# A change to a kernel

A Trainium2 kernel in raw Bass. Each change is traced through the code before it is run; then its result is given, and at the end why.

## The inputs

From the reference program:

~~~python
D_MODEL = 1024
BATCH = 1
SEQ = 128
DEPTH = 1
DEC_BATCH = 1
DEC_SEQ = 512
PAST_LEN = 128
GRID_W = 64
D_RNN = D_MODEL
RNN_HEADS = 16
RNN_BLOCK = D_RNN // RNN_HEADS
RG_CONV_W = 4
RG_C = 8.0
D_CONV = D_MODEL
CONV_K = 31
N_EXPERTS = 16
EC_CAPACITY = 2
D_FF_E = 2 * D_MODEL
D_IN = D_RNN + 2 * D_CONV + 2 * D_MODEL
EPS = 1e-6
kernel_name = 'hybrid_rglru_conformer_ecmoe_diffusion_step'
_drawn_inputs = setup_inputs
def setup_inputs(seed: int = 0) -> dict:
    key = jax.random.key(seed)
    ks = jax.random.split(key, 32)
    f32 = jnp.float32
    nrm = lambda k, shape, s: jax.random.normal(k, shape, f32) * s
    u = jax.random.uniform(ks[12], (DEPTH, 2, D_RNN), f32, minval=0.9, maxval=0.999)
    a0 = u ** (1.0 / RG_C)
    lam = jnp.log(a0) - jnp.log1p(-a0)
    return {
        'x_prompt': nrm(ks[0], (BATCH, SEQ, D_MODEL), 1.0),
        'x_sample': nrm(ks[1], (DEC_BATCH, DEC_SEQ, D_MODEL), 1.0),
        'state_rglru': nrm(ks[2], (DEC_BATCH, DEPTH, 2, D_RNN), 0.5),
        'c': nrm(ks[3], (DEC_BATCH, D_MODEL), 1.0),
        'c_ctx': nrm(ks[4], (D_MODEL,), 1.0),
        'norm1_g': 1.0 + nrm(ks[5], (DEPTH, D_MODEL), 0.02),
        'norm2_g': 1.0 + nrm(ks[6], (DEPTH, D_MODEL), 0.02),
        'w_mod': nrm(ks[7], (DEPTH, D_MODEL, 6 * D_MODEL), 0.5 * D_MODEL ** -0.5),
        'b_mod': nrm(ks[8], (DEPTH, 6 * D_MODEL), 0.01),
        'w_in': nrm(ks[9], (DEPTH, D_MODEL, D_IN), D_MODEL ** -0.5),
        'rnn_conv_w': nrm(ks[10], (DEPTH, RG_CONV_W, D_RNN), RG_CONV_W ** -0.5),
        'rnn_conv_b': nrm(ks[11], (DEPTH, D_RNN), 0.01),
        'rnn_gate_w': nrm(ks[13], (DEPTH, 2, 2, RNN_HEADS, RNN_BLOCK, RNN_BLOCK), RNN_BLOCK ** -0.5),
        'rnn_gate_b': nrm(ks[14], (DEPTH, 2, 2, D_RNN), 0.01),
        'rnn_lambda': lam,
        'w_rnn_out': nrm(ks[15], (DEPTH, D_RNN, D_MODEL), D_RNN ** -0.5),
        'conv_dw_w': nrm(ks[16], (DEPTH, CONV_K, D_CONV), CONV_K ** -0.5),
        'conv_dw_b': nrm(ks[17], (DEPTH, D_CONV), 0.01),
        'conv_ln_g': 1.0 + nrm(ks[18], (DEPTH, D_CONV), 0.02),
        'conv_ln_b': nrm(ks[19], (DEPTH, D_CONV), 0.01),
        'w_conv_out': nrm(ks[20], (DEPTH, D_CONV, D_MODEL), D_CONV ** -0.5),
        'w_out': nrm(ks[21], (DEPTH, D_MODEL, D_MODEL), D_MODEL ** -0.5),
        'w_router': nrm(ks[22], (DEPTH, D_MODEL, N_EXPERTS), D_MODEL ** -0.5),
        'w_e1': nrm(ks[23], (DEPTH, N_EXPERTS, D_MODEL, D_FF_E), D_MODEL ** -0.5),
        'w_e3': nrm(ks[24], (DEPTH, N_EXPERTS, D_MODEL, D_FF_E), D_MODEL ** -0.5),
        'w_e2': nrm(ks[25], (DEPTH, N_EXPERTS, D_FF_E, D_MODEL), D_FF_E ** -0.5),
        'final_norm_g': 1.0 + nrm(ks[26], (D_MODEL,), 0.02),
    }
def setup_inputs(seed=0):
    import zlib
    import numpy as np
    out = dict(_drawn_inputs(seed))
    spreads = {}
    factors = {'norm1_g': 5.482,
     'norm2_g': 8.0,
     'rnn_gate_b': 8.0,
     'conv_dw_b': 8.0,
     'conv_ln_g': 8.0,
     'conv_ln_b': 8.0,
     'final_norm_g': 2.781}
    for name, (base, spread) in spreads.items():
        noise = np.random.default_rng([zlib.crc32(name.encode()), seed]).standard_normal(out[name].shape)
        drawn = base * np.exp(spread * noise) if base else spread * noise
        out[name] = __import__('jax').numpy.asarray(drawn.astype(out[name].dtype))
    for name, factor in factors.items():
        out[name] = (out[name] * factor).astype(out[name].dtype)
    return out
~~~

## The kernel

This version passes the check below. Parts that the changes do not touch are left out, as marked.

~~~python
from contextlib import ExitStack
import concourse.bass as bass
from concourse import mybir
P = 128
D = 1024
KD = D // P
NP, NS = 128, 512
N = NP + NS
NT = N // P
HALF = N // 2
GRID_W = 64
GRID_H = NS // GRID_W
TAPS4 = 4
TAPS31 = 31
MID = TAPS31 // 2
E = 16
FF = 2 * D
KF = FF // P
CAP_P = 2 * NP // E
CAP_S = 2 * NS // E
CAP = CAP_S + CAP_P
DIN = 5 * D
EPS = 1e-6
RG_C = 8.0
S0 = NP + 3
LX = 644
LXP = LX + TAPS4
ALU = mybir.AluOpType
ACT = mybir.ActivationFunctionType
AX = mybir.AxisListType
F32 = mybir.dt.float32
F32R = mybir.dt.float32r
U32 = mybir.dt.uint32
C_BMOD, C_N1, C_N2, C_C, C_CTX, C_LNG, C_LNB, C_TAB = 0, 48, 56, 64, 72, 80, 88, 96
G_STATE, G_RCB, G_CDB, G_RCW, G_GB, G_LAM, G_CDW, G_NLAM = 0, 2, 3, 4, 8, 12, 14, 45
NG = 47
NCOLS = C_TAB + 8 * NG
SLOT = 4096
NSLOT = 6
WA_OFF = 0
TEMPS = 2 * SLOT
MOE_SLOTS = [2, 3, 0, 1, 4, 5]
class Steps:
    def __init__(self, eng, sem):
        self.eng, self.sem, self.n = eng, sem, 0
    def did(self, ins):
        ins.then_inc(self.sem, 1)
        self.n += 1
    def wait(self, back=0):
        if self.n > back:
            self.eng.wait_ge(self.sem, self.n - back)
    def restart(self):
        self.wait()
        self.eng.sem_clear(self.sem)
        self.n = 0
def conv_ranges():
    prompt, sample = [], []
    for k in range(TAPS31):
        s = k - MID
        if s:
            a, b = max(0, -s), min(NP, NP - s)
            prompt.append((k, a, b, s))
        if s and abs(s) < GRID_H:
            a, b = max(0, -s) * GRID_W, (GRID_H - max(0, s)) * GRID_W
            sample.append((k, NP + a, NP + b, s * GRID_W))
    out = []
    while prompt or sample:
        out += [c.pop(0) for c in (prompt, sample) if c]
    return out
def trunk_layer(nc, a):
# ... lines 71 to 73 left out
    w_mod = a["w_mod"][0].rearrange("(k p) c -> p k c", p=P)
# ... lines 75 to 80 left out
    w_e2 = a["w_e2"][0].rearrange("e (k p) f -> e p k f", p=P)
    w_e2_rows = a["w_e2"][0].rearrange("e (q k p) f -> p (e q) k f", k=4, p=P)
    gate_w = a["rnn_gate_w"][0].rearrange("a g h i j -> i (a g) h j")
    mod_rows = nc.dram_tensor("mod_rows", [2, 6 * D], F32, kind="Internal").ap()
    xn_dram = nc.dram_tensor("xn_dram", [N, D], F32, kind="Internal").ap()
    acc_dram = nc.dram_tensor("acc_dram", [N, D], F32, kind="Internal").ap()
    with ExitStack() as ctx:
        place = {}
        def sb(name, shape, dt=F32):
            place[name] = -(-nc.sbuf_base // 32) * 32
            return ctx.enter_context(nc.sbuf_tensor(name, shape, dt))
        def rounded(name, under, at, *shape):
            return nc.alloc_sbuf_tensor_at(name, [P, *shape], F32R, offset=place[under] + 4 * at)
        def sem(name):
            return ctx.enter_context(nc.semaphore(name))
        ring = sb("ring", [P, NSLOT * SLOT])
        uT = sb("uT", [P, KD, N])
        xr = sb("xr", [P, NT, D])
        ya = sb("ya", [P, KD, N])
# ... lines 100 to 103 left out
        cols = sb("cols", [P, NCOLS])
        cur = sb("cur", [P, NG, 2])
        modc = sb("modc", [P, 48, 2])
        a1 = sb("a1", [P, KD, 2])
        a2 = sb("a2", [P, KD, 2])
        ident = sb("ident", [P, P])
        ones = sb("ones", [P, P])
        vecs = sb("vecs", [P, 4, P])
        silu_c = sb("silu_c", [P, KD, 2])
        sp = sb("sp", [P, 5, 16])
        last = sb("last", [P, 2, KD])
        last_t = sb("last_t", [16, P])
        wr = sb("wr", [P, KD, E])
        rstat = sb("rstat", [P, 4, NT])
# ... lines 118 to 127 left out
        ps = ctx.enter_context(nc.psum_tensor("ps", [P, 8, 512], F32))
        def flat(t):
            return t[:, :, :].rearrange("p a b -> p (a b)")
        ya_f, cu_f = flat(ya), flat(cu)
        def slot(s, n=1):
            return ring[:, s * SLOT:(s + n) * SLOT]
        def temps(at, *shape):
            n = 1
            for s in shape:
                n *= s
            v = ring[:, TEMPS + at:TEMPS + at + n]
            names = "abcd"[:len(shape)]
            if len(shape) == 1:
                return v
            return v.rearrange(f"p ({' '.join(names)}) -> p {' '.join(names)}",
                               **dict(zip(names[1:], shape[1:])))
# ... lines 144 to 156 left out
        merged = temps(2 * SLOT, NT, D)
        xn2 = merged
        xn1 = cu_f.rearrange("p (t d) -> p t d", t=NT)
        mod_row = ya_f[0:2, 0:2 * D]
        mT = uT
        vT = uT
        g1b = cu_f[:, 0:2 * D].rearrange("p (s d) -> p s d", s=2)
        bias1 = cu_f[:, 2 * D:3 * D]
        bias2 = cu_f[:, 3 * D:4 * D]
        prod = cu_f[:, 4 * D:5 * D].rearrange("p (b c) -> p b c", b=2)
        g2b = ya_f[0:CAP, 0:D]
        xe = ya_f[0:CAP, D:2 * D]
        ye = ya_f[0:CAP, 2 * D:3 * D]
# ... lines 170 to 178 left out
        vec_loaded = sem("vec_loaded")
        x_loaded = sem("x_loaded")
        wr_loaded = sem("wr_loaded")
        consts_ready = sem("consts_ready")
        cols_turned = sem("cols_turned")
        cols_ready = sem("cols_ready")
        silu_ready = sem("silu_ready")
        exp_lam_ready = sem("exp_lam_ready")
        decay_ready = sem("decay_ready")
        mod_loaded = [sem(f"mod_loaded{s}") for s in range(4)]
        mod_used = [sem(f"mod_used{s}") for s in range(4)]
        mod_row_ready = sem("mod_row_ready")
        mod_row_stored = sem("mod_row_stored")
        mod_turned = sem("mod_turned")
        modc_ready = sem("modc_ready")
        a12_ready = sem("a12_ready")
# ... lines 195 to 198 left out
        xn1_ready = sem("xn1_ready")
        xt_turned = sem("xt_turned")
        ut_sample = sem("ut_sample")
        ut_prompt = sem("ut_prompt")
# ... lines 203 to 238 left out
        mt_turned = sem("mt_turned")
        mt_sample = sem("mt_sample")
        mt_prompt = sem("mt_prompt")
        rows_loaded = sem("rows_loaded")
# ... lines 243 to 288 left out
        dve_step = sem("dve_step")
# ... lines 290 to 292 left out
        def wa(kind):
            return ring[:, WA_OFF + 2048 * kind:WA_OFF + 2048 * (kind + 1)].rearrange("p (k c) -> p k c", k=KD)
        def wb(p, m):
            at = 2 * p * SLOT + 2048 * m
            return ring[:, at:at + 2048].rearrange("p (k c) -> p k c", k=KD)
        def sg_ab(g):
            return flat(sg)[:, 512 * g:512 * g + 512].rearrange("p (m c) -> p m c", m=2)
        def chunk_source(e, m):
            if m < 8:
                w = (w_e1, w_e3)[m // 2 % 2]
                return w[e, :, 4 * (m % 2):4 * (m % 2) + 4, (m // 4) * D:(m // 4 + 1) * D]
            return w_e2[e, :, 4 * (m - 8):4 * (m - 8) + 4, :]
        def chunk(m):
            return slot(MOE_SLOTS[m % NSLOT]).rearrange("p (k c) -> p k c", k=4)
        def w_lo(m):
            return ring_lo[:, MOE_SLOTS[m % NSLOT], :, :]
        def units(i, m, half=1):
            return i * 24 + (2 * m + half + 1)
        def product_done(eng, i, m):
            eng.wait_ge(unit_used, units(i, m))
        @block.sync
        def _(eng):
            def load_mod(i, s):
                eng.dma_start(slot(s).rearrange("p (k c) -> p k c", k=2),
                              w_mod[:, 2 * s:2 * s + 2, bass.ds(i * (2 * D), 2 * D)]).then_inc(mod_loaded[s], 16)
            def load_a(i, kind):
                eng.dma_start(wa(kind), w_in[:, :, bass.ds(i * 256 + kind * D, 256)]).then_inc(wa_loaded[kind], 16)
            def load_gates(i):
                for t in range(2):
                    for half in range(2):
                        eng.dma_start(gw[64 * half:64 * half + 64, t, :, 64 * half:64 * half + 64],
                                      gate_w[:, :, bass.ds(i * 4 + (2 * t + half), 1), :].rearrange("i g h j -> i g (h j)"))\
                            .then_inc(gw_loaded, 16)
            for s in range(4):
                load_mod(0, s)
            with eng.Fori(0, 2) as i:
                for s in range(4):
                    eng.wait_ge(mod_used[s], i + 1)
                    load_mod(i + 1, s)
            eng.wait_ge(mod_used[0], 3)
            eng.wait_ge(mod_used[1], 3)
            for kind in range(3):
                load_a(0, kind)
            eng.wait_ge(consts_ready, 4)
# ... lines 337 to 345 left out
            def load_b(i, p):
                at = i * 512 + p * 256
                for m, (w, off) in enumerate(((w_in, 3 * D), (w_in, 4 * D), (w_ro, 0), (w_co, 0))):
                    eng.dma_start(wb(p, m), w[:, :, bass.ds(at + off, 256)]).then_inc(wb_loaded[p], 16)
# ... lines 350 to 361 left out
                    .then_inc(wc_loaded[h], 16)
            eng.wait_ge(pab_done, 4 * NT)
            eng.wait_ge(mod_row_stored, 16 * 3)
            for s in range(2):
                eng.dma_start(g1b[:, s, :], mod_rows[s:s + 1, 2 * D:3 * D].broadcast_to([P, D])).then_inc(rows_loaded, 16)
            eng.dma_start(bias1, a["b_mod"][0:1, 2 * D:3 * D].broadcast_to([P, D])).then_inc(rows_loaded, 16)
            eng.dma_start(bias2, a["b_mod"][0:1, 5 * D:6 * D].broadcast_to([P, D])).then_inc(rows_loaded, 16)
            eng.dma_start(g2b[0:CAP_S, :], mod_rows[1:2, 5 * D:6 * D].broadcast_to([CAP_S, D])).then_inc(rows_loaded, 16)
            eng.dma_start(g2b[CAP_S:CAP, :], mod_rows[0:1, 5 * D:6 * D].broadcast_to([CAP_P, D])).then_inc(rows_loaded, 16)
            def load_chunk(e, m):
                eng.dma_start(chunk(m), chunk_source(e, m)).then_inc(w_loaded[MOE_SLOTS[m % NSLOT]], 16)
            load_chunk(0, 0)
# ... lines 374 to 406 left out
        def _(eng):
            step = Steps(eng, pool_step)
            step.did(eng.memset(ident[:, :], 0.0))
            step.wait()
            eng.affine_select(out=ident[:, :], in_=ident[:, :], compare_op=ALU.not_equal, fill=1.0,
                              base=0, pattern=[[-1, P]], channel_multiplier=1).then_inc(consts_ready, 1)
            eng.memset(ones[:, :], 1.0).then_inc(consts_ready, 1)
            eng.memset(xpad[:, :, :], 0.0).then_inc(consts_ready, 1)
            eng.memset(gw[:, :, :, :], 0.0).then_inc(consts_ready, 1)
            with eng.Fori(0, 3) as i:
                eng.wait_ge(mod_row_ready, i + 1)
                eng.dma_start(mod_rows[:, bass.ds(i * (2 * D), 2 * D)], mod_row).then_inc(mod_row_stored, 16)
            with eng.Fori(0, 4) as i:
                for n in range(4):
                    t, d = n // 2, n % 2
                    eng.wait_ge(gate_sig, i * 8 + (2 * n + 2))
                    eng.wait_ge(xc_ready, i * 2 + (t + 1))
                    eng.tensor_tensor(lr_i[:, t, d, :], lr_i[:, t, d, :], xc[:, t, :], ALU.mult).then_inc(ix_ready, 1)
                for t in range(2):
                    eng.wait_ge(conv_done, i * 2 + (t + 1))
                    eng.tensor_copy(cu[:, bass.ds(i * 2 + t, 1), :], cv[:, t:t + 1, :]).then_inc(cv_copied, 1)
            def gather(col):
                step.did(eng.tensor_copy(idx_g[:, :], idx_t[:, bass.ds(col, 1)]))
                step.wait()
                eng.indirect_dma_start(out=xe, out_offset=None, in_=xn_dram,
                                       in_offset=bass.IndirectOffsetOnAxis(ap=idx_g[:, 0:1], axis=0))\
                    .then_inc(xe_loaded, 16)
            eng.wait_ge(idx_ready, 3)
            eng.wait_ge(rows_stored, 16 * 2 * NT)
            gather(0)
            step.restart()
            with eng.Fori(0, E) as i:
                eng.wait_ge(xe_turned, i + 1)
                eng.wait_ge(xe_loaded, i * 16 + 16)
                gather(i + 1)
                step.did(eng.tensor_copy(idx_s[:, :], idx_t[:, bass.ds(i, 1)]))
                step.wait()
                eng.wait_ge(ye_ready, i + 1)
                eng.indirect_dma_start(out=acc_dram, out_offset=bass.IndirectOffsetOnAxis(ap=idx_s[:, 0:1], axis=0),
                                       in_=ye, in_offset=None, compute_op=ALU.add).then_inc(scattered, 16)
                step.restart()
                eng.wait_ge(scattered, i * 16 + 16)
        @block.scalar
        def _(eng):
            def vec_in(rows, tile, src):
                n = src.shape[0]
                eng.dma_start(vecs[rows:rows + n, tile, :], src).then_inc(vec_loaded, 16)
            def rows_of(v):
                return v.rearrange("(r p) -> r p", p=P)
            vec_in(C_C, 0, rows_of(a["c"][0]))
            vec_in(C_CTX, 0, rows_of(a["c_ctx"]))
            vec_in(C_BMOD, 0, rows_of(a["b_mod"][0]))
            vec_in(C_N1, 0, rows_of(a["norm1_g"][0]))
            vec_in(C_N2, 0, rows_of(a["norm2_g"][0]))
# ... lines 461 to 472 left out
                eng.dma_start(xr[:, t, :], x_prompt if t == 0 else x_sample[t - 1]).then_inc(x_loaded, 16)
            eng.dma_start(wr[:, :, :], w_router).then_inc(wr_loaded, 16)
            step = Steps(eng, act_step)
            eng.wait_ge(cols_ready, 1)
            for s, c in enumerate((C_CTX, C_C)):
                eng.activation(silu_c[:, :, s], cols[:, c:c + KD], ACT.Silu).then_inc(silu_ready, 1)
            lam = cols[:, C_TAB + 8 * G_LAM:C_TAB + 8 * G_LAM + 16]
            step.did(eng.activation(sp[:, 0, :], lam, ACT.Abs))
            step.wait()
            eng.activation(sp[:, 1, :], sp[:, 0, :], ACT.Exp, scale=-1.0).then_inc(exp_lam_ready, 1)
            eng.wait_ge(x_loaded, 16 * NT)
            for t in range(NT):
                if t:
                    eng.wait_ge(ssq_ready, t)
                eng.activation(xn1[:, t, :], xr[:, t, :], ACT.Square, accum_out=rstat[:, 0, t:t + 1]).then_inc(ssq_ready, 1)
            eng.wait_ge(ms_ready, 1)
            eng.activation(rstat[:, 2, :], rstat[:, 1, :], ACT.Sqrt).then_inc(root_ready, 1)
            eng.wait_ge(r_ready, 1)
            for t in range(NT):
                eng.activation(xn1[:, t, :], xr[:, t, :], ACT.Copy, scale=rstat[:, 3, t:t + 1]).then_inc(xn1_ready, 1)
            eng.wait_ge(a12_ready, 2)
            for k in range(KD):
                eng.wait_ge(xt_turned, k + 1)
                eng.activation(uT[:, k, 0:NP], ps[:, 2 * (k % 4) + 1, 0:NP], ACT.Identity,
                               scale=a1[:, k, 0:1], bias=modc[:, k, 0:1]).then_inc(ut_prompt, 1)
            step.restart()
            eng.wait_ge(consts_ready, 4)
            with eng.Fori(0, 4) as i:
                for t in range(2):
# ... lines 502 to 577 left out
            def hi_piece(i, m, free):
                eng.wait_ge(w_loaded[MOE_SLOTS[m % NSLOT]], i * 32 + 16 * (m // NSLOT + 1))
                for half in range(2):
                    if free is not None:
                        eng.wait_ge(unit_used, units(*free, half))
                    eng.activation(w_hi[m % 2][:, 2 * half:2 * half + 2, :], chunk(m)[:, 2 * half:2 * half + 2, :],
                                   ACT.Copy).then_inc(unit_hi, 1)
            def hi_xe(n):
                eng.wait_ge(xe_modulated, n)
                eng.activation(xe_hi[:, :, :], xeT[:, :, :], ACT.Copy).then_inc(xe_hi_ready, 1)
            def swish(i, half):
                product_done(eng, i, 4 * half + 1)
                eng.activation(hs[:, half * D:(half + 1) * D].rearrange("c (b f) -> c b f", b=2), ps[0:CAP, 0:2, :],
                               ACT.Silu).then_inc(h1_silu, 1)
            def hi_h(i, half):
                eng.wait_ge(h_turned, i * 2 + (half + 1))
                eng.activation(h_hi[:, 8 * half:8 * half + 8, :].rearrange("p (b k) c -> p b (k c)", b=2),
                               ps[:, 6:8, 0:4 * CAP], ACT.Copy).then_inc(h_hi_ready, 1)
# ... lines 596 to 622 left out
        @block.vector
        def _(eng):
            step = Steps(eng, dve_step)
            eng.wait_ge(cols_turned, 1)
            eng.tensor_copy(cols[:, 0:C_TAB + 8 * G_NLAM], ps[:, 0, 0:C_TAB + 8 * G_NLAM]).then_inc(cols_ready, 1)
            lam = cols[:, C_TAB + 8 * G_LAM:C_TAB + 8 * G_LAM + 16]
            nlam = cols[:, C_TAB + 8 * G_NLAM:C_TAB + 8 * G_NLAM + 16]
            z, s, s2, poly = sp[:, 1, :], sp[:, 2, :], sp[:, 3, :], sp[:, 4, :]
# ... lines 631 to 650 left out
            step.wait()
            step.did(eng.tensor_scalar(lam, s, RG_C, None, ALU.mult))
            eng.tensor_scalar(nlam, s, -RG_C, None, ALU.mult).then_inc(decay_ready, 1)
            def inverse_root(ssq_sem, n, ms_sem, root_sem, t0, t1):
                eng.wait_ge(ssq_sem, n)
                eng.tensor_scalar(rstat[:, 1, t0:t1], rstat[:, 0, t0:t1], 1.0 / D, EPS, ALU.mult, ALU.add).then_inc(ms_sem, 1)
            inverse_root(ssq_ready, NT, ms_ready, root_ready, 0, NT)
            eng.wait_ge(root_ready, 1)
            eng.reciprocal(rstat[:, 3, :], rstat[:, 2, :]).then_inc(r_ready, 1)
            with eng.Fori(0, 3) as i:
                eng.wait_ge(mod_used[3], i + 1)
                eng.tensor_copy(mod_row.rearrange("s (b c) -> s b c", b=4), ps[0:2, 1:5, :]).then_inc(mod_row_ready, 1)
                eng.wait_ge(mod_turned, i + 1)
                src = ps[:, 5, 0:32].rearrange("p (j s) -> p j s", s=2)
                bias = cols[:, bass.ds(i * 16, 16)].rearrange("p (j o) -> p j o", o=1)
                for h in range(2):
                    ins = eng.tensor_tensor(modc[:, bass.ds(i * 16, 16), h:h + 1], src[:, :, h:h + 1], bias, ALU.add)
                ins.then_inc(modc_ready, 1)
                eng.wait_ge(mod_row_stored, i * 16 + 16)
            eng.wait_ge(modc_ready, 3)
            for n, (dst, v, c) in enumerate(((a1, 1, C_N1), (a2, 4, C_N2))):
                for s in range(2):
                    ins = eng.scalar_tensor_tensor(out=dst[:, :, s], in0=modc[:, v * KD:v * KD + KD, s], scalar=1.0,
                                                   in1=cols[:, c:c + KD], op0=ALU.add, op1=ALU.mult)
                    if s == 0:
                        step.did(ins)
                ins.then_inc(a12_ready, 1)
            eng.wait_ge(a12_ready, 2)
            for k in range(KD):
                eng.wait_ge(xt_turned, k + 1)
                eng.tensor_scalar(uT[:, k, NP:N], ps[:, 2 * (k % 4), :], a1[:, k, 1:2], modc[:, k, 1:2], ALU.mult, ALU.add)\
                    .then_inc(ut_sample, 1)
            eng.wait_ge(decay_ready, 1)
            table = cols[:, C_TAB:NCOLS].rearrange("p (g c) -> p g c", c=KD)
            ranges = conv_ranges()
            step.restart()
            with eng.Fori(0, 4) as i:
# ... lines 688 to 776 left out
            for k in range(KD):
                eng.wait_ge(mt_turned, k + 1)
                eng.tensor_copy(mT[:, k, NP:N], ps[:, 2 * (k % 4), :]).then_inc(mt_sample, 1)
            eng.wait_ge(rows_loaded, 16 * 6)
            for s in range(2):
                step.did(eng.tensor_tensor(g1b[:, s, :], g1b[:, s, :], bias1, ALU.add))
            eng.tensor_tensor(g2b, g2b, bias2[0:CAP, :], ALU.add).then_inc(rows_ready, 1)
# ... lines 784 to 839 left out
            def modulate_xe():
                for k in range(KD):
                    b, c = 6 + k // 4, CAP * (k % 4)
                    for s, lo, hi in ((1, 0, CAP_S), (0, CAP_S, CAP)):
                        ins = eng.tensor_scalar(xeT[:, k, lo:hi], ps[:, b, c + lo:c + hi], a2[:, k, s:s + 1],
                                                modc[:, 24 + k, s:s + 1], ALU.mult, ALU.add)
                ins.then_inc(xe_modulated, 1)
            def split_piece(i, m):
                for half in range(2):
                    w = chunk(m)[:, 2 * half:2 * half + 2, :]
                    eng.wait_ge(unit_hi, units(i, m, half))
                    eng.tensor_tensor(w_lo(m)[:, 2 * half:2 * half + 2, :], w,
                                      w_hi[m % 2][:, 2 * half:2 * half + 2, :].bitcast(F32), ALU.subtract)\
                        .then_inc(unit_split, 1)
            def split_xe(n):
                eng.wait_ge(xe_turned, n)
                modulate_xe()
                eng.wait_ge(xe_hi_ready, n)
                eng.tensor_tensor(xe_lo[:, :, :], xeT[:, :, :], xe_hi[:, :, :].bitcast(F32), ALU.subtract).then_inc(xeT_ready, 1)
            def hidden(i, half):
                eng.wait_ge(h1_silu, i * 2 + (half + 1))
                product_done(eng, i, 4 * half + 3)
                v = hs[:, half * D:(half + 1) * D].rearrange("c (b f) -> c b f", b=2)
                eng.tensor_tensor(v, v, ps[0:CAP, 2:4, :], ALU.mult).then_inc(h_ready, 1)
            def split_h(i, half):
                eng.wait_ge(h_hi_ready, i * 2 + (half + 1))
                hi, lo = (x[:, 8 * half:8 * half + 8, :].rearrange("p (b k) c -> p b (k c)", b=2) for x in (h_hi, h_lo))
                eng.tensor_tensor(lo, ps[:, 6:8, 0:4 * CAP], hi.bitcast(F32), ALU.subtract).then_inc(hT_ready, 1)
            def output(i):
                product_done(eng, i, 11)
                gate = gate_t[:, E - 1:E] if i is E - 1 else gate_t[:, bass.ds(i, 1)]
                eng.scalar_tensor_tensor(out=ye.rearrange("c (b f) -> c b f", b=2), in0=ps[0:CAP, 4:6, :], scalar=gate,
                                         in1=g2b.rearrange("c (b f) -> c b f", b=2), op0=ALU.mult, op1=ALU.mult)\
                    .then_inc(ye_ready, 1)
# ... lines 874 to 903 left out
        @block.tensor
        def _(eng):
            eng.wait_ge(consts_ready, 4)
            eng.wait_ge(vec_loaded, 16 * 15)
            for tile, rows, to in ((0, P, 0), (1, 80, P), (2, P, 208), (3, 8 * TAPS31 - P, 336)):
                ins = eng.transpose(ps[:, 0, to:to + rows], vecs[0:rows, tile, :], ident[0:rows, 0:rows])
            ins.then_inc(cols_turned, 1)
            eng.wait_ge(silu_ready, 2)
            with eng.Fori(0, 3) as i:
                for s in range(4):
                    eng.wait_ge(mod_loaded[s], i * 16 + 16)
                    w = slot(s).rearrange("p (k c) -> p k c", k=2)
                    for kk in range(2):
                        k = 2 * s + kk
                        for b in range(4):
                            ins = eng.matmul(ps[0:2, 1 + b, :], silu_c[:, k, :], w[:, kk, 512 * b:512 * b + 512],
                                             start=k == 0, stop=k == KD - 1)
                    ins.then_inc(mod_used[s], 1)
                eng.wait_ge(mod_row_ready, i + 1)
                for j in range(16):
                    ins = eng.matmul(ps[:, 5, 2 * j:2 * j + 2], mod_row[:, P * j:P * j + P], ident[0:2, 0:2], start=True, stop=True)
                ins.then_inc(mod_turned, 1)
            eng.wait_ge(modc_ready, 3)
            def turn_rows(rows, wait_rows, done, emptied):
                for k in range(KD):
                    if k >= 4:
                        for e in emptied:
                            eng.wait_ge(e, k - 3)
                    for t in range(NT):
                        if wait_rows is not None and k == 0:
                            eng.wait_ge(wait_rows, t + 1)
                        b = 2 * (k % 4) + (t == 0)
                        c = 0 if t == 0 else P * (t - 1)
                        ins = eng.transpose(ps[:, b, c:c + P], rows[:, t, P * k:P * k + P], ident[:, :])
                    ins.then_inc(done, 1)
            turn_rows(xn1, xn1_ready, xt_turned, (ut_sample, ut_prompt))
            eng.wait_ge(ut_sample, KD)
            eng.wait_ge(ut_prompt, KD)
            with eng.Fori(0, 4) as i:
                for n, (kind, t, done) in enumerate(((0, 0, xr_done), (0, 1, xr_done), (1, 0, xv_done), (2, 0, xg_done),
                                                     (1, 1, xv_done), (2, 1, xg_done))):
                    if t == 0:
# ... lines 946 to 984 left out
            with eng.Fori(0, 2) as i:
                for s in range(2 * NT):
# ... lines 987 to 991 left out
                    for m, (x, done) in enumerate(((uT, None), (uT, gab_done), (ya, None), (cu, pab_done))):
# ... lines 993 to 995 left out
                        if done is not None:
                            ins.then_inc(done, 1)
                eng.wait_ge(merged_ready, i * (2 * NT) + 2 * NT)
            turn_rows(merged, None, mt_turned, (mt_sample, mt_prompt))
            eng.wait_ge(mt_sample, KD)
            eng.wait_ge(mt_prompt, KD)
            for t in range(NT):
# ... lines 1003 to 1044 left out
            def turn_xe(n):
                eng.wait_ge(xe_loaded, n * 16)
                for k in range(KD):
                    ins = eng.transpose(ps[:, 6 + k // 4, CAP * (k % 4):CAP * (k % 4) + CAP], xe[:, P * k:P * k + P],
                                        ident[0:CAP, 0:CAP])
                ins.then_inc(xe_turned, 1)
            def turn_h(half):
                for k in range(8):
                    ins = eng.transpose(ps[:, 6 + k // 4, CAP * (k % 4):CAP * (k % 4) + CAP],
                                        hs[:, (8 * half + k) * P:(8 * half + k + 1) * P], ident[0:CAP, 0:CAP])
                ins.then_inc(h_turned, 1)
# ... lines 1056 to 1069 left out
                def token_product(m, bank):
                    for part in range(2):
                        rows_times(m + part, bank, xe_hi, xe_lo, 4 * part, part == 0, part == 1)
                def hidden_product(m):
                    rows_times(m, 4, h_hi, h_lo, 4 * (m - 8), m == 8, m == 11)
# ... lines 1075 to 1090 left out
_INS = ["x_prompt", "x_sample", "state_rglru", "c", "c_ctx", "norm1_g", "norm2_g", "w_mod", "b_mod", "w_in",
        "rnn_conv_w", "rnn_conv_b", "rnn_gate_w", "rnn_gate_b", "rnn_lambda", "w_rnn_out", "conv_dw_w", "conv_dw_b",
        "conv_ln_g", "conv_ln_b", "w_conv_out", "w_out", "w_router", "w_e1", "w_e3", "w_e2", "final_norm_g"]
_OUTS = [("y_prompt", (1, NP, D)), ("y_sample", (1, NS, D)), ("new_state", (1, 1, 2, D))]
def kernel(**inputs):
# ... lines 1096 to 1100 left out
    for name in _INS:
        x = np.ascontiguousarray(inputs[name])
        arrays[f"in_{name}"] = x
        args[name] = nc.dram_tensor(f"in_{name}", x.shape, mybir.dt.from_np(x.dtype), kind="ExternalInput").ap()
    for name, shape in _OUTS:
        args[name] = nc.dram_tensor(f"out_{name}", shape, F32, kind="ExternalOutput").ap()
# ... lines 1107 to 1110 left out
~~~

## The check

Each version is built for the chip and then run in the instruction-level simulator with its race detector on. The run must end, and the outputs must be finite and agree with the reference within bounds. A version can fail by a data race, a semaphore race, a deadlock, NaN or inf, wrong values, a read of memory that it has not written, or a refusal by the build. The simulator fills memory that was never written with NaN and refuses most reads of bytes that still belong to an earlier tile. The race detector takes semaphore waits and drains, with what follows from them, as order. Queue order serves between TensorE's matmuls and transposes, except in the row-tile case below; on another engine it does not order a compute instruction's write after an earlier compute instruction's read, whatever the distance. It also counts as data races, when nothing orders them, two engines on one PSUM bank and 32-partition quadrant, reads included; two matmuls from different row tiles of one tiling mode into one bank and quadrant; and two Pool instructions in which different Q7 cores both read or both write the same 16 partitions, the cores being counted from each operand's start partition. A wait on an engine's compute instruction covers its earlier compute instructions. Most reads of SBUF or PSUM bytes last written under another tensor's name are refused, padding included.

## Change 1, to the kernel above

~~~diff
--- before.py
+++ after.py
@@ -31,7 +31,7 @@
 F32 = mybir.dt.float32
 F32R = mybir.dt.float32r
 U32 = mybir.dt.uint32
-C_BMOD, C_N1, C_N2, C_C, C_CTX, C_LNG, C_LNB, C_TAB = 0, 48, 56, 64, 72, 80, 88, 96
+C_BMOD, C_N1, C_N2, C_LNG, C_LNB, C_TAB = 0, 48, 56, 64, 72, 80
 G_STATE, G_RCB, G_CDB, G_RCW, G_GB, G_LAM, G_CDW, G_NLAM = 0, 2, 3, 4, 8, 12, 14, 45
 NG = 47
 NCOLS = C_TAB + 8 * NG
@@ -81,7 +81,7 @@
     w_e2 = a["w_e2"][0].rearrange("e (k p) f -> e p k f", p=P)
     w_e2_rows = a["w_e2"][0].rearrange("e (q k p) f -> p (e q) k f", k=4, p=P)
     gate_w = a["rnn_gate_w"][0].rearrange("a g h i j -> i (a g) h j")
-    mod_rows = nc.dram_tensor("mod_rows", [2, 6 * D], F32, kind="Internal").ap()
+    mod_rows = nc.dram_tensor("mod_rows", [4, 6 * D], F32, kind="Internal").ap()
     xn_dram = nc.dram_tensor("xn_dram", [N, D], F32, kind="Internal").ap()
     acc_dram = nc.dram_tensor("acc_dram", [N, D], F32, kind="Internal").ap()
     with ExitStack() as ctx:
@@ -109,7 +109,9 @@
         ident = sb("ident", [P, P])
         ones = sb("ones", [P, P])
         vecs = sb("vecs", [P, 4, P])
-        silu_c = sb("silu_c", [P, KD, 2])
+        c_rows = sb("c_rows", [2 * KD, P])
+        silu_c = sb("silu_c", [P, 2, KD])
+        silu_parts = sb("silu_parts", [P, KD, 4], F32R)
         sp = sb("sp", [P, 5, 16])
         last = sb("last", [P, 2, KD])
         last_t = sb("last_t", [16, P])
@@ -157,12 +159,16 @@
         merged = temps(2 * SLOT, NT, D)
         xn2 = merged
         xn1 = cu_f.rearrange("p (t d) -> p t d", t=NT)
-        mod_row = ya_f[0:2, 0:2 * D]
+        mod_row = ya_f[0:4, 0:2 * D]
+        mod_lo = rounded("mod_lo", "ring", 0, 4, 2, 2 * D)
+        mod_hi = rounded("mod_hi", "ring", 4 * SLOT, 2, 2, 2 * D)
         mT = uT
         vT = uT
         g1b = cu_f[:, 0:2 * D].rearrange("p (s d) -> p s d", s=2)
         bias1 = cu_f[:, 2 * D:3 * D]
         bias2 = cu_f[:, 3 * D:4 * D]
+        g1b_lo = ya_f[:, D:3 * D].rearrange("p (s d) -> p s d", s=2)
+        g2b_lo = ya_f[0:CAP, 3 * D:4 * D]
         prod = cu_f[:, 4 * D:5 * D].rearrange("p (b c) -> p b c", b=2)
         g2b = ya_f[0:CAP, 0:D]
         xe = ya_f[0:CAP, D:2 * D]
@@ -182,11 +188,16 @@
         consts_ready = sem("consts_ready")
         cols_turned = sem("cols_turned")
         cols_ready = sem("cols_ready")
+        c_loaded = sem("c_loaded")
+        c_turned = sem("c_turned")
         silu_ready = sem("silu_ready")
+        silu_split = sem("silu_split")
         exp_lam_ready = sem("exp_lam_ready")
         decay_ready = sem("decay_ready")
         mod_loaded = [sem(f"mod_loaded{s}") for s in range(4)]
-        mod_used = [sem(f"mod_used{s}") for s in range(4)]
+        mod_hi_ready = sem("mod_hi_ready")
+        mod_split = sem("mod_split")
+        mod_used = sem("mod_used")
         mod_row_ready = sem("mod_row_ready")
         mod_row_stored = sem("mod_row_stored")
         mod_turned = sem("mod_turned")
@@ -312,9 +323,10 @@
             eng.wait_ge(unit_used, units(i, m))
         @block.sync
         def _(eng):
-            def load_mod(i, s):
+            def load_mod(n):
+                i, s = n // 4, n % 4
                 eng.dma_start(slot(s).rearrange("p (k c) -> p k c", k=2),
-                              w_mod[:, 2 * s:2 * s + 2, bass.ds(i * (2 * D), 2 * D)]).then_inc(mod_loaded[s], 16)
+                              w_mod[:, 2 * s:2 * s + 2, i * (2 * D):(i + 1) * (2 * D)]).then_inc(mod_loaded[s], 16)
             def load_a(i, kind):
                 eng.dma_start(wa(kind), w_in[:, :, bass.ds(i * 256 + kind * D, 256)]).then_inc(wa_loaded[kind], 16)
             def load_gates(i):
@@ -323,14 +335,11 @@
                         eng.dma_start(gw[64 * half:64 * half + 64, t, :, 64 * half:64 * half + 64],
                                       gate_w[:, :, bass.ds(i * 4 + (2 * t + half), 1), :].rearrange("i g h j -> i g (h j)"))\
                             .then_inc(gw_loaded, 16)
-            for s in range(4):
-                load_mod(0, s)
-            with eng.Fori(0, 2) as i:
-                for s in range(4):
-                    eng.wait_ge(mod_used[s], i + 1)
-                    load_mod(i + 1, s)
-            eng.wait_ge(mod_used[0], 3)
-            eng.wait_ge(mod_used[1], 3)
+            for n in range(12):
+                if n >= 4:
+                    eng.wait_ge(mod_used, 2 * (n - 4) + 2)
+                load_mod(n)
+            eng.wait_ge(mod_used, 2 * 9 + 2)
             for kind in range(3):
                 load_a(0, kind)
             eng.wait_ge(consts_ready, 4)
@@ -362,12 +371,16 @@
                     .then_inc(wc_loaded[h], 16)
             eng.wait_ge(pab_done, 4 * NT)
             eng.wait_ge(mod_row_stored, 16 * 3)
-            for s in range(2):
-                eng.dma_start(g1b[:, s, :], mod_rows[s:s + 1, 2 * D:3 * D].broadcast_to([P, D])).then_inc(rows_loaded, 16)
+            for g, first in ((g1b, 0), (g1b_lo, 2)):
+                for s in range(2):
+                    eng.dma_start(g[:, s, :], mod_rows[first + s:first + s + 1, 2 * D:3 * D].broadcast_to([P, D]))\
+                        .then_inc(rows_loaded, 16)
             eng.dma_start(bias1, a["b_mod"][0:1, 2 * D:3 * D].broadcast_to([P, D])).then_inc(rows_loaded, 16)
             eng.dma_start(bias2, a["b_mod"][0:1, 5 * D:6 * D].broadcast_to([P, D])).then_inc(rows_loaded, 16)
-            eng.dma_start(g2b[0:CAP_S, :], mod_rows[1:2, 5 * D:6 * D].broadcast_to([CAP_S, D])).then_inc(rows_loaded, 16)
-            eng.dma_start(g2b[CAP_S:CAP, :], mod_rows[0:1, 5 * D:6 * D].broadcast_to([CAP_P, D])).then_inc(rows_loaded, 16)
+            for g, first in ((g2b, 0), (g2b_lo, 2)):
+                for s, lo, hi in ((1, 0, CAP_S), (0, CAP_S, CAP)):
+                    eng.dma_start(g[lo:hi, :], mod_rows[first + s:first + s + 1, 5 * D:6 * D].broadcast_to([hi - lo, D]))\
+                        .then_inc(rows_loaded, 16)
             def load_chunk(e, m):
                 eng.dma_start(chunk(m), chunk_source(e, m)).then_inc(w_loaded[MOE_SLOTS[m % NSLOT]], 16)
             load_chunk(0, 0)
@@ -413,9 +426,9 @@
             eng.memset(ones[:, :], 1.0).then_inc(consts_ready, 1)
             eng.memset(xpad[:, :, :], 0.0).then_inc(consts_ready, 1)
             eng.memset(gw[:, :, :, :], 0.0).then_inc(consts_ready, 1)
-            with eng.Fori(0, 3) as i:
+            for i in range(3):
                 eng.wait_ge(mod_row_ready, i + 1)
-                eng.dma_start(mod_rows[:, bass.ds(i * (2 * D), 2 * D)], mod_row).then_inc(mod_row_stored, 16)
+                eng.dma_start(mod_rows[:, i * (2 * D):(i + 1) * (2 * D)], mod_row).then_inc(mod_row_stored, 16)
             with eng.Fori(0, 4) as i:
                 for n in range(4):
                     t, d = n // 2, n % 2
@@ -453,8 +466,8 @@
                 eng.dma_start(vecs[rows:rows + n, tile, :], src).then_inc(vec_loaded, 16)
             def rows_of(v):
                 return v.rearrange("(r p) -> r p", p=P)
-            vec_in(C_C, 0, rows_of(a["c"][0]))
-            vec_in(C_CTX, 0, rows_of(a["c_ctx"]))
+            eng.dma_start(c_rows[0:KD, :], rows_of(a["c_ctx"])).then_inc(c_loaded, 16)
+            eng.dma_start(c_rows[KD:2 * KD, :], rows_of(a["c"][0])).then_inc(c_loaded, 16)
             vec_in(C_BMOD, 0, rows_of(a["b_mod"][0]))
             vec_in(C_N1, 0, rows_of(a["norm1_g"][0]))
             vec_in(C_N2, 0, rows_of(a["norm2_g"][0]))
@@ -473,28 +486,61 @@
                 eng.dma_start(xr[:, t, :], x_prompt if t == 0 else x_sample[t - 1]).then_inc(x_loaded, 16)
             eng.dma_start(wr[:, :, :], w_router).then_inc(wr_loaded, 16)
             step = Steps(eng, act_step)
+            eng.wait_ge(c_turned, 1)
+            step.did(eng.activation(silu_c[:, :, :], ps[:, 7, 0:2 * KD].rearrange("p (s k) -> p s k", s=2), ACT.Silu))
+            step.wait()
+            eng.activation(silu_parts[:, :, 0:2].rearrange("p k s -> p s k"), silu_c[:, :, :], ACT.Copy).then_inc(silu_ready, 1)
+            def mod_high(n):
+                eng.wait_ge(mod_loaded[n % 4], 16 * (n // 4 + 1))
+                for half in range(2):
+                    if n >= 2:
+                        eng.wait_ge(mod_used, 2 * (n - 2) + half + 1)
+                    eng.activation(mod_hi[:, n % 2, half, :], slot(n % 4)[:, 2 * D * half:2 * D * half + 2 * D], ACT.Copy)\
+                        .then_inc(mod_hi_ready, 1)
+            def mod_sums(i):
+                eng.wait_ge(mod_used, 8 * i + 8)
+                if i:
+                    eng.wait_ge(mod_row_stored, 16 * i)
+                    eng.wait_ge(mod_turned, i)
+                b = 4 * (i % 2)
+                eng.activation(mod_row.rearrange("s (b c) -> s b c", b=4), ps[0:4, b:b + 4, :], ACT.Copy).then_inc(mod_row_ready, 1)
+            mod_high(0)
+            mod_high(1)
             eng.wait_ge(cols_ready, 1)
-            for s, c in enumerate((C_CTX, C_C)):
-                eng.activation(silu_c[:, :, s], cols[:, c:c + KD], ACT.Silu).then_inc(silu_ready, 1)
             lam = cols[:, C_TAB + 8 * G_LAM:C_TAB + 8 * G_LAM + 16]
             step.did(eng.activation(sp[:, 0, :], lam, ACT.Abs))
             step.wait()
             eng.activation(sp[:, 1, :], sp[:, 0, :], ACT.Exp, scale=-1.0).then_inc(exp_lam_ready, 1)
+            mod_high(2)
             eng.wait_ge(x_loaded, 16 * NT)
             for t in range(NT):
                 if t:
                     eng.wait_ge(ssq_ready, t)
                 eng.activation(xn1[:, t, :], xr[:, t, :], ACT.Square, accum_out=rstat[:, 0, t:t + 1]).then_inc(ssq_ready, 1)
+            mod_high(3)
             eng.wait_ge(ms_ready, 1)
             eng.activation(rstat[:, 2, :], rstat[:, 1, :], ACT.Sqrt).then_inc(root_ready, 1)
+            mod_high(4)
             eng.wait_ge(r_ready, 1)
             for t in range(NT):
                 eng.activation(xn1[:, t, :], xr[:, t, :], ACT.Copy, scale=rstat[:, 3, t:t + 1]).then_inc(xn1_ready, 1)
-            eng.wait_ge(a12_ready, 2)
-            for k in range(KD):
+            mod_sums(0)
+            mod_high(5)
+            def ut_part(k):
                 eng.wait_ge(xt_turned, k + 1)
-                eng.activation(uT[:, k, 0:NP], ps[:, 2 * (k % 4) + 1, 0:NP], ACT.Identity,
+                eng.activation(uT[:, k, 0:NP], ps[:, 2 * (k % 2) + 1, 0:NP], ACT.Identity,
                                scale=a1[:, k, 0:1], bias=modc[:, k, 0:1]).then_inc(ut_prompt, 1)
+            eng.wait_ge(a12_ready, 1)
+            for n in (6, 7):
+                mod_high(n)
+                for k in range(KD // 2):
+                    ut_part(KD // 2 * (n - 6) + k)
+            for n in range(8, 10):
+                mod_high(n)
+            mod_sums(1)
+            for n in range(10, 12):
+                mod_high(n)
+            mod_sums(2)
             step.restart()
             eng.wait_ge(consts_ready, 4)
             with eng.Fori(0, 4) as i:
@@ -623,8 +669,34 @@
         @block.vector
         def _(eng):
             step = Steps(eng, dve_step)
+            def inverse_root(ssq_sem, n, ms_sem, root_sem, t0, t1):
+                eng.wait_ge(ssq_sem, n)
+                eng.tensor_scalar(rstat[:, 1, t0:t1], rstat[:, 0, t0:t1], 1.0 / D, EPS, ALU.mult, ALU.add).then_inc(ms_sem, 1)
+            def mod_low(n):
+                for half in range(2):
+                    eng.wait_ge(mod_hi_ready, 2 * n + half + 1)
+                    eng.tensor_tensor(mod_lo[:, n % 4, half, :], slot(n % 4)[:, 2 * D * half:2 * D * half + 2 * D],
+                                      mod_hi[:, n % 2, half, :].bitcast(F32), ALU.subtract).then_inc(mod_split, 1)
+            def mod_columns(i):
+                eng.wait_ge(mod_turned, i + 1)
+                src = ps[:, 4 * (i % 2), 0:32].rearrange("p (j s) -> p j s", s=2)
+                for h in range(2):
+                    ins = eng.tensor_tensor(modc[:, 16 * i:16 * i + 16, h], src[:, :, h], cols[:, 16 * i:16 * i + 16], ALU.add)
+                ins.then_inc(modc_ready, 1)
+            def modulated(dst, v, c):
+                eng.wait_ge(modc_ready, 1 if v == 1 else 3)
+                for s in range(2):
+                    ins = eng.scalar_tensor_tensor(out=dst[:, :, s], in0=modc[:, v * KD:v * KD + KD, s], scalar=1.0,
+                                                   in1=cols[:, c:c + KD], op0=ALU.add, op1=ALU.mult)
+                ins.then_inc(a12_ready, 1)
+                eng.wait_ge(a12_ready, 1 if v == 1 else 2)
+            eng.wait_ge(silu_ready, 1)
+            eng.tensor_tensor(silu_parts[:, :, 2:4].rearrange("p k s -> p s k"), silu_c[:, :, :],
+                              silu_parts[:, :, 0:2].bitcast(F32).rearrange("p k s -> p s k"), ALU.subtract).then_inc(silu_split, 1)
+            mod_low(0)
+            mod_low(1)
             eng.wait_ge(cols_turned, 1)
-            eng.tensor_copy(cols[:, 0:C_TAB + 8 * G_NLAM], ps[:, 0, 0:C_TAB + 8 * G_NLAM]).then_inc(cols_ready, 1)
+            eng.tensor_copy(cols[:, 0:C_TAB + 8 * G_NLAM], ps[:, 6, 0:C_TAB + 8 * G_NLAM]).then_inc(cols_ready, 1)
             lam = cols[:, C_TAB + 8 * G_LAM:C_TAB + 8 * G_LAM + 16]
             nlam = cols[:, C_TAB + 8 * G_NLAM:C_TAB + 8 * G_NLAM + 16]
             z, s, s2, poly = sp[:, 1, :], sp[:, 2, :], sp[:, 3, :], sp[:, 4, :]
@@ -651,35 +723,28 @@
             step.wait()
             step.did(eng.tensor_scalar(lam, s, RG_C, None, ALU.mult))
             eng.tensor_scalar(nlam, s, -RG_C, None, ALU.mult).then_inc(decay_ready, 1)
-            def inverse_root(ssq_sem, n, ms_sem, root_sem, t0, t1):
-                eng.wait_ge(ssq_sem, n)
-                eng.tensor_scalar(rstat[:, 1, t0:t1], rstat[:, 0, t0:t1], 1.0 / D, EPS, ALU.mult, ALU.add).then_inc(ms_sem, 1)
+            mod_low(2)
             inverse_root(ssq_ready, NT, ms_ready, root_ready, 0, NT)
+            mod_low(3)
             eng.wait_ge(root_ready, 1)
             eng.reciprocal(rstat[:, 3, :], rstat[:, 2, :]).then_inc(r_ready, 1)
-            with eng.Fori(0, 3) as i:
-                eng.wait_ge(mod_used[3], i + 1)
-                eng.tensor_copy(mod_row.rearrange("s (b c) -> s b c", b=4), ps[0:2, 1:5, :]).then_inc(mod_row_ready, 1)
-                eng.wait_ge(mod_turned, i + 1)
-                src = ps[:, 5, 0:32].rearrange("p (j s) -> p j s", s=2)
-                bias = cols[:, bass.ds(i * 16, 16)].rearrange("p (j o) -> p j o", o=1)
-                for h in range(2):
-                    ins = eng.tensor_tensor(modc[:, bass.ds(i * 16, 16), h:h + 1], src[:, :, h:h + 1], bias, ALU.add)
-                ins.then_inc(modc_ready, 1)
-                eng.wait_ge(mod_row_stored, i * 16 + 16)
-            eng.wait_ge(modc_ready, 3)
-            for n, (dst, v, c) in enumerate(((a1, 1, C_N1), (a2, 4, C_N2))):
-                for s in range(2):
-                    ins = eng.scalar_tensor_tensor(out=dst[:, :, s], in0=modc[:, v * KD:v * KD + KD, s], scalar=1.0,
-                                                   in1=cols[:, c:c + KD], op0=ALU.add, op1=ALU.mult)
-                    if s == 0:
-                        step.did(ins)
-                ins.then_inc(a12_ready, 1)
-            eng.wait_ge(a12_ready, 2)
-            for k in range(KD):
-                eng.wait_ge(xt_turned, k + 1)
-                eng.tensor_scalar(uT[:, k, NP:N], ps[:, 2 * (k % 4), :], a1[:, k, 1:2], modc[:, k, 1:2], ALU.mult, ALU.add)\
-                    .then_inc(ut_sample, 1)
+            mod_low(4)
+            mod_low(5)
+            mod_columns(0)
+            modulated(a1, 1, C_N1)
+            for n in (6, 7):
+                mod_low(n)
+                for k in range(KD // 2 * (n - 6), KD // 2 * (n - 5)):
+                    eng.wait_ge(xt_turned, k + 1)
+                    eng.tensor_scalar(uT[:, k, NP:N], ps[:, 2 * (k % 2), :], a1[:, k, 1:2], modc[:, k, 1:2], ALU.mult, ALU.add)\
+                        .then_inc(ut_sample, 1)
+            mod_low(8)
+            mod_low(9)
+            mod_columns(1)
+            mod_low(10)
+            mod_low(11)
+            mod_columns(2)
+            modulated(a2, 4, C_N2)
             eng.wait_ge(decay_ready, 1)
             table = cols[:, C_TAB:NCOLS].rearrange("p (g c) -> p g c", c=KD)
             ranges = conv_ranges()
@@ -777,7 +842,10 @@
             for k in range(KD):
                 eng.wait_ge(mt_turned, k + 1)
                 eng.tensor_copy(mT[:, k, NP:N], ps[:, 2 * (k % 4), :]).then_inc(mt_sample, 1)
-            eng.wait_ge(rows_loaded, 16 * 6)
+            eng.wait_ge(rows_loaded, 16 * 10)
+            step.did(eng.tensor_tensor(g1b, g1b, g1b_lo, ALU.add))
+            step.did(eng.tensor_tensor(g2b, g2b, g2b_lo, ALU.add))
+            step.wait()
             for s in range(2):
                 step.did(eng.tensor_tensor(g1b[:, s, :], g1b[:, s, :], bias1, ALU.add))
             eng.tensor_tensor(g2b, g2b, bias2[0:CAP, :], ALU.add).then_inc(rows_ready, 1)
@@ -904,41 +972,63 @@
         @block.tensor
         def _(eng):
             eng.wait_ge(consts_ready, 4)
-            eng.wait_ge(vec_loaded, 16 * 15)
-            for tile, rows, to in ((0, P, 0), (1, 80, P), (2, P, 208), (3, 8 * TAPS31 - P, 336)):
-                ins = eng.transpose(ps[:, 0, to:to + rows], vecs[0:rows, tile, :], ident[0:rows, 0:rows])
-            ins.then_inc(cols_turned, 1)
-            eng.wait_ge(silu_ready, 2)
-            with eng.Fori(0, 3) as i:
-                for s in range(4):
-                    eng.wait_ge(mod_loaded[s], i * 16 + 16)
-                    w = slot(s).rearrange("p (k c) -> p k c", k=2)
-                    for kk in range(2):
-                        k = 2 * s + kk
-                        for b in range(4):
-                            ins = eng.matmul(ps[0:2, 1 + b, :], silu_c[:, k, :], w[:, kk, 512 * b:512 * b + 512],
-                                             start=k == 0, stop=k == KD - 1)
-                    ins.then_inc(mod_used[s], 1)
+            eng.wait_ge(c_loaded, 32)
+            eng.transpose(ps[:, 7, 0:2 * KD], c_rows[:, :], ident[0:2 * KD, 0:2 * KD]).then_inc(c_turned, 1)
+            def mod_products(n):
+                i, s = n // 4, n % 4
+                eng.wait_ge(mod_split, 2 * n + 2)
+                for kk in range(2):
+                    k = 2 * s + kk
+                    for b in range(4):
+                        for part, w in enumerate((mod_hi[:, n % 2, kk, :], mod_lo[:, s, kk, :])):
+                            ins = eng.matmul(ps[0:4, 4 * (i % 2) + b, :], silu_parts[:, k, :], w[:, 512 * b:512 * b + 512],
+                                             start=k == 0 and part == 0, stop=k == KD - 1 and part == 1)
+                    ins.then_inc(mod_used, 1)
+            def mod_turn(i):
                 eng.wait_ge(mod_row_ready, i + 1)
                 for j in range(16):
-                    ins = eng.matmul(ps[:, 5, 2 * j:2 * j + 2], mod_row[:, P * j:P * j + P], ident[0:2, 0:2], start=True, stop=True)
+                    for part in range(2):
+                        ins = eng.matmul(ps[:, 4 * (i % 2), 2 * j:2 * j + 2], mod_row[:, P * j:P * j + P],
+                                         ident[0:4, 2 * part:2 * part + 2], start=part == 0, stop=part == 1)
                 ins.then_inc(mod_turned, 1)
-            eng.wait_ge(modc_ready, 3)
-            def turn_rows(rows, wait_rows, done, emptied):
-                for k in range(KD):
-                    if k >= 4:
-                        for e in emptied:
-                            eng.wait_ge(e, k - 3)
-                    for t in range(NT):
-                        if wait_rows is not None and k == 0:
-                            eng.wait_ge(wait_rows, t + 1)
-                        b = 2 * (k % 4) + (t == 0)
-                        c = 0 if t == 0 else P * (t - 1)
-                        ins = eng.transpose(ps[:, b, c:c + P], rows[:, t, P * k:P * k + P], ident[:, :])
-                    ins.then_inc(done, 1)
-            turn_rows(xn1, xn1_ready, xt_turned, (ut_sample, ut_prompt))
+            def turn_row_tile(rows, k, banks, done, emptied):
+                if k >= banks // 2:
+                    for e in emptied:
+                        eng.wait_ge(e, k - banks // 2 + 1)
+                for t in range(NT):
+                    b = 2 * (k % (banks // 2)) + (t == 0)
+                    c = 0 if t == 0 else P * (t - 1)
+                    ins = eng.transpose(ps[:, b, c:c + P], rows[:, t, P * k:P * k + P], ident[:, :])
+                ins.then_inc(done, 1)
+            eng.wait_ge(silu_split, 1)
+            mod_products(0)
+            mod_products(1)
+            eng.wait_ge(vec_loaded, 16 * 13)
+            first = C_TAB + 8 * G_RCW
+            for tile, rows, to in ((0, first, 0), (1, 80, first), (2, P, first + 80), (3, 8 * TAPS31 - P, first + 80 + P)):
+                ins = eng.transpose(ps[:, 6, to:to + rows], vecs[0:rows, tile, :], ident[0:rows, 0:rows])
+            ins.then_inc(cols_turned, 1)
+            mod_products(2)
+            mod_products(3)
+            eng.wait_ge(cols_ready, 1)
+            mod_products(4)
+            mod_turn(0)
+            mod_products(5)
+            eng.wait_ge(xn1_ready, NT)
+            eng.wait_ge(modc_ready, 1)
+            for n in (6, 7):
+                for k in range(KD // 2 * (n - 6), KD // 2 * (n - 5)):
+                    turn_row_tile(xn1, k, 4, xt_turned, (ut_sample, ut_prompt))
+                mod_products(n)
             eng.wait_ge(ut_sample, KD)
             eng.wait_ge(ut_prompt, KD)
+            mod_products(8)
+            mod_products(9)
+            mod_turn(1)
+            mod_products(10)
+            mod_products(11)
+            mod_turn(2)
+            eng.wait_ge(modc_ready, 3)
             with eng.Fori(0, 4) as i:
                 for n, (kind, t, done) in enumerate(((0, 0, xr_done), (0, 1, xr_done), (1, 0, xv_done), (2, 0, xg_done),
                                                      (1, 1, xv_done), (2, 1, xg_done))):
@@ -996,7 +1086,8 @@
                         if done is not None:
                             ins.then_inc(done, 1)
                 eng.wait_ge(merged_ready, i * (2 * NT) + 2 * NT)
-            turn_rows(merged, None, mt_turned, (mt_sample, mt_prompt))
+            for k in range(KD):
+                turn_row_tile(merged, k, 8, mt_turned, (mt_sample, mt_prompt))
             eng.wait_ge(mt_sample, KD)
             eng.wait_ge(mt_prompt, KD)
             for t in range(NT):
~~~

### Trace

1. The diff, in order.
 - Constants: C_C and C_CTX go and C_TAB becomes 80.
 - `mod_rows` becomes 4 rows. New tensors are `c_rows`, `silu_parts` (F32R) and a re-laid `silu_c`.
 - `mod_row` becomes `ya_f[0:4, 0:2*D]`. `mod_lo` lies on ring slots 0-3 and `mod_hi` on slots 4-5. `g1b_lo` and `g2b_lo` lie in `ya_f`.
 - New semaphores are c_loaded, c_turned, silu_split, mod_hi_ready and mod_split; mod_used becomes one semaphore.
 - Sync: 12 unrolled loads, and ten row loads instead of six.
 - Pool: the store loop is unrolled.
 - Scalar: silu from bank 7, `mod_high`, `mod_sums`, and uT parts on a bank pair.
 - Vector: `mod_low`, `mod_columns`, `modulated`; the old three-trip loop is removed; g1b and g2b sums are added.
 - Tensor: new products, turns and row transposes.

2. Does the smaller C_TAB break the column table? `first = C_TAB + 8 * G_RCW` = 80+32 = 112 rows of tile 0. Tile 1 fills columns 112-191, tile 2 192-319, tile 3 320-439. C_TAB+8*G_CDW = 192 and C_TAB+8*G_NLAM = 440, which match. The copy of 440 columns fits bank 6. Two vector loads move to `c_loaded`, so 15 becomes 13 and `c_loaded` reaches 32.

3. Silu order: c_ctx fills rows 0-7 and c rows 8-15, so bank 7 column s*8+k gives s=0 for the prompt, as before. The hi parts fill columns 0:2 of `silu_parts`, the lo parts 2:4. PE waits silu_split, which follows silu_ready. The four output rows hold hi and lo sums; `ident[0:4, 2*part:2*part+2]` adds rows s and 2+s. Operands are legal: matmuls read SBUF, and the new PSUM readers are Scalar and Vector.

4. Names over the ring: `mod_lo[:, s]` is 2*2048 = 4096 elements, exactly slot s. DVE reads `slot(n % 4)` as ring bytes and writes the same positions as mod_lo; PE reads mod_lo; the next DMA rewrites ring. Each reader uses the name last written. The in-place subtract has one element to one element. mod_hi, 8192 elements, fills slots 4-5. Whether an early Pool memset target sits in slots 4-5 depends on lines left out.

5. Reuse of those buffers.
 - Load n waits `2 * (n - 4) + 2`: n=4 waits 2, n=8 waits 10, n=11 waits 16. Each product chunk increments twice, so chunk n-4 is finished.
 - mod_high(2) waits 1 and 2 for its halves, mod_high(11) waits 19 and 20. PE's products came after mod_split, so DVE's read of mod_hi is covered as well.
 - load_a waits 20, chunk 9 done; wa covers 6144 elements, slots 0 and half of 1, whose last chunks are 8 and 9.

6. PSUM banks.
 - Row groups 0, 1, 2 use banks 0-3, 4-7, 0-3. Chunk 4 enters banks 4-7 after silu_split (bank 7 read) and cols_ready (bank 6 read).
 - mod_turn(0) writes bank 0 after mod_row_ready 1. The xn1 transposes enter banks 0-3 after modc_ready 1; k=2 waits ut 1, k=7 waits ut 6.
 - Chunk 8 enters banks 0-3 after both ut counts reach 8. mod_turn(1) uses bank 4 while chunks 10 and 11 use 0-3. modc_ready 3 then guards the main loop.
 - PSUM flags: in a turn, each column pair is closed before the next `start` clears the bank's bits, which the Trainium skill's PSUM page says leaves data alone. Each product bank holds one group. No collision appears.

7. Can the new order deadlock?
 - ACT does high 0 and 1, then cols_ready; DVE does low 0 and 1, then the copy; PE does products 0 and 1, then the cols transposes. It moves.
 - high(2) needs product 0; high(3) precedes ms_ready, while DVE does inverse_root before low(3). high(4) comes after the root and needs product 2.
 - mod_sums(0) needs count 8, product 3, after low(3). high(5) needs 8; low(5) precedes mod_columns(0), and PE's mod_turn(0) does not need chunk 5.
 - In the middle, high(6) needs product 4, uT parts 0-3 need the transposes and `a12_ready` 1, and high(7) needs product 5.
 - Last, high(10) and high(11) need products 8 and 9, which precede mod_turn(1). mod_sums(2) needs 24, stored 32, turned 2. All are reachable.

8. Row loads: g1b and g1b_lo give four, biases two, g2b and g2b_lo four: 10, as `16 * 10` asks. `g1b_lo` at D:3D overlaps xe and ye, but those loads follow pab_done, and DVE sums before rows_ready. The added sums are followed by `step.wait()` before the bias adds.

9. Which waits went with the removed Vector loop? It ended each trip with `eng.wait_ge(mod_row_stored, i * 16 + 16)`, so its last trip waited 48 before Vector went on. Now `mod_sums(i)` waits `16 * i`: 16 for i=1, 32 for i=2, nothing for the third store. Sync still waits `16 * 3`, but after `eng.wait_ge(pab_done, 4 * NT)`.

10. Does the third store matter to anyone before that? It reads `mod_row`, partitions 0-3, elements 0-2047 of `ya`, which is ya[:, 0:3, :] and 128 elements of row 3. `ya` is also the operand `(ya, None)` of the products that lead to pab_done, so its branch values are written in the four-trip loop, before the sync wait.

11. Is another path able to order that store before the ya writes? mod_row_ready 3 starts the DMA, and mod_turned 3 and modc_ready 3 follow PE's read of mod_row, not the DMA's. Pool's ix_ready and cv_copied come from Pool instructions after the DMA was issued. The Trainium skill's DMA page makes the full semaphore increment the sign that a transfer is done, so these do not cover it. Printed waits on mod_row_stored are only 16, 32 and the late 48. The ya-writing lines are left out; a wait there of their own would close this, but the old code had no need of one.

12. Space: c_rows adds 512 bytes, silu_parts 128, and cols shrinks by 64. The growth is small and the total cannot be formed.

13. Weighing: counts, banks, names and progress close. The unclosed access is the third `mod_rows` store reading `ya` against the loop's first ya writes on partitions 0-3. The real time between them is long, so values would probably survive, but the detector goes by order. The forecast is a data race there, with doubt only from the lines left out.

Verdict before the run: it fails with a data race (chance of passing: 25 in 100).

### Result

The version failed with a data race.

~~~text
RaceCondition: Single-core race (core 0)
WRITE(ya) without proper synchronization with prior op READ(ya) that updates mod_row_stored to 48, but this WRITE only waited on mod_row_stored >= 32. The prior op is SDMA packets on SWDGE queue 0 (qPoolDynamic) engines 0,1,2,3 (#2 on engine 0).
Prior Instruction I-357 :  PL DMACopy wait:S[mod_row_ready]>=3 out=[dt.float32@mod_rows_set+4096:[[6144, 4], [1, 2048]]] in=[dt.float32@ya_set:[[5120, 4], [1, 2048]]] queue=qPoolDynamic mode=Copy oob_is_err=True cce_op=AluOpType.bypass single_packet=False ant_dge_precooked=False  update:S[mod_row_stored]+=16
Current Instruction I-1516 : DVE TensorTensor out=[dt.float32@ya_set:R[DVE_tmp_1521][[5120, 128], [1, 128]]] in=[dt.float32@ring_set+8192:[[24576, 128], [1, 128]], dt.float32@ring_set+8836:[[24576, 128], [1, 128]]] op=AluOpType.add  update:S[dve_step]++1
~~~

## Trying a fix

Steps 9 to 11 found this. I-357 is the third `mod_rows` store, whose read of `ya` completes at `mod_row_stored` 48. The DVE write I-1516 inherits only 32, from `mod_sums(2)`. Vector's removed wait must return before `modc_ready` 3, which also holds back TensorE's main loop.

~~~diff
--- before.py
+++ after.py
@@ -744,4 +744,5 @@
             mod_low(10)
             mod_low(11)
+            eng.wait_ge(mod_row_stored, 16 * 3)
             mod_columns(2)
             modulated(a2, 4, C_N2)
~~~

Three stores add 16 each, so Vector reaches 48 before any main-loop write of `ya`, and TensorE gets that order through `modc_ready` 3. The third store needs only `mod_row_ready` 3, for which Vector's last contribution is `mod_low(11)`, already issued, so no cycle arises. No space or count changes. The doubt is a second fault that this race hid, such as one in the `g1b_lo` rows or in left-out lines. Chance of passing: 84 in 100.

The patched version passed the check.

The pass confirms the missing wait and shows no second fault for the checker; the patched version was not run on a chip. The patch cures the fault. The cause's "must return before `modc_ready` 3" is too strong: just before Vector's `eng.Fori(0, 4)` would also order its writes of `ya`. The chosen place gives up overlap of the third store with `mod_columns(2)`, `modulated(a2, 4, C_N2)` and TensorE's main loop.

## Why change 1 failed

The rule is that a buffer which a DMA reads may be rewritten by a compute engine only behind semaphore waits or drains from which that DMA's completion follows, such as a wait for that DMA's full count, its own or one inherited from another engine. Before the change, the last trip of Vector's loop made that wait, ahead of the whole main loop.

On a chip the hazard is real: the Trainium skill's DMA page makes the full increment the sign that data has landed, and nothing else orders this read before the write. A late store would put wrong gate rows into `mod_rows`. The long gap makes that unlikely; not run. The rule comes from the message, that page and the section on the check.

The trace in hindsight. Steps 9 to 11 decided it: the lost last wait, its value against the one left, and `ya` as the bytes under `mod_row`. Step 10's extent recounts: with N = 640, 2048 elements are three rows, or 1920, and 128 more, on partitions 0-3. Step 9's 48 recounts as 2*16+16. Step 11 left a doubt over the left-out `ya` writers; the result settles it for the Vector write that it names. The pass of the patched version shows no other fault for the checker, including at step 4's open question on early memsets over `mod_hi`.

To carry over. When a loop is removed, list the semaphore value its last trip waited for, and find who now waits for that value before the buffer that a DMA reads is written again under its other use.
